# A change to a kernel

A Trainium2 kernel in raw Bass. Each change is traced through the code before it is run; then its result is given, and at the end why.

## The inputs

From the reference program:

~~~python
D_MODEL = 1024
BATCH = 1
SEQ = 256
DEPTH = 1
CHUNK = 64
EPS = 1e-6
GLA_HEADS = 4
GLA_DK = D_MODEL // 2
GLA_DV = D_MODEL
GLA_HK = GLA_DK // GLA_HEADS
GLA_HV = GLA_DV // GLA_HEADS
GLA_GATE_RANK = 16
GLA_GATE_NORMALIZER = 16.0
SSM_EXPAND = 2
SSM_DINNER = SSM_EXPAND * D_MODEL
SSM_HEADDIM = 64
SSM_HEADS = SSM_DINNER // SSM_HEADDIM
SSM_GROUPS = 8
SSM_HPG = SSM_HEADS // SSM_GROUPS
SSM_DSTATE = 128
SSM_CONV = 4
SSM_CONV_DIM = SSM_DINNER + 2 * SSM_GROUPS * SSM_DSTATE
MOE_GROUPS = 4
MOE_EPG = 8
MOE_EXPERTS = MOE_GROUPS * MOE_EPG
MOE_TOPK = 2
MOE_DFF = 256
N_BRANCH = 2
N_MOD = 6
IN_SIZES = (GLA_DK, GLA_DK, GLA_DV, GLA_DV, GLA_GATE_RANK, SSM_DINNER, SSM_CONV_DIM, SSM_HEADS, N_BRANCH * D_MODEL)
D_IN = GLA_DK + GLA_DK + GLA_DV + GLA_DV + GLA_GATE_RANK + SSM_DINNER + SSM_CONV_DIM + SSM_HEADS + N_BRANCH * D_MODEL
kernel_name = 'hybrid_gla_ssd_hmoe_adaln'
~~~

The reference program's inputs, by name, type and shape:

~~~text
x: float32 [1, 256, 1024]
c: float32 [1, 1024]
ada_w: float32 [1, 1024, 6144]
ada_b: float32 [1, 6144]
norm1_g: float32 [1, 1024]
w_in: float32 [1, 1024, 11312]
gla_w_gk2: float32 [1, 16, 512]
gla_b_gk: float32 [1, 512]
gla_norm_g: float32 [1, 256]
conv_w: float32 [1, 4, 4096]
conv_b: float32 [1, 4096]
dt_bias: float32 [1, 32]
a_log: float32 [1, 32]
d_skip: float32 [1, 32]
ssm_norm_g: float32 [1, 2048]
w_oa: float32 [1, 1024, 1024]
w_ob: float32 [1, 2048, 1024]
w_out: float32 [1, 1024, 1024]
norm2_g: float32 [1, 1024]
router_group_w: float32 [1, 1024, 4]
router_group_b: float32 [1, 4]
router_expert_w: float32 [1, 1024, 32]
router_expert_b: float32 [1, 32]
expert_w1: float32 [1, 4, 8, 1024, 256]
expert_w3: float32 [1, 4, 8, 1024, 256]
expert_w2: float32 [1, 4, 8, 256, 1024]
final_norm_g: float32 [1024]
~~~

## The kernel

This version passes the check below. Parts that the changes do not touch are left out, as marked.

~~~python
from contextlib import ExitStack
import concourse.bass as bass
from concourse import mybir
F32, F32R, I32 = mybir.dt.float32, mybir.dt.float32r, mybir.dt.int32
ALU = mybir.AluOpType
ACT = mybir.ActivationFunctionType
AX_X = mybir.AxisListType.X
P = 128
T = 256
TT = T // P
D = 1024
KD = D // P
CH = 64
NC = T // CH
EPS = 1e-6
GH, HK, HV, RANK = 4, 128, 256, 16
SH, SP_, SG, NS = 32, 64, 8, 128
DI = SH * SP_
# ... lines 19 to 24 left out
JOBS = 2 * T // W
OFF = {}
_at = 0
for _n, _w in (("q", 512), ("k", 512), ("v", 1024), ("g", 1024), ("gk", RANK), ("z", DI), ("xbc", CONV_CH),
               ("dt", SH), ("gate", 2 * D)):
    OFF[_n] = _at
    _at += _w
COL, _at = {"conv_w": 0}, 128
for _n, _w in (("conv_b", 32), ("ssm_g", 16), ("norm1", 8), ("norm2", 8), ("ada_b", 48), ("c", 8), ("gla_g", 2)):
# ... lines 34 to 44 stand in the diff
for _n, _i in BLOCKS:
    for _h in range(2):
        PIECES += [(_n, _i, _h, r) for r in range(2 if _n == "ob" else 1)]
PIECE_AT = {p_: i for i, p_ in enumerate(PIECES)}
SPLITS = [p_ for p_ in PIECES if p_[0] != "ada"]
SPLIT_AT = {p_: i for i, p_ in enumerate(SPLITS)}
UNITS = [b_ for b_ in BLOCKS if b_[0] != "ada"]
# ... lines 52 to 70 stand in the diff
        PLAN += [("gO", t, hp) for t in range(TT) for hp in range(2)]
    else:
        PLAN += [("U", _i - 1, c) for c in range(3)] + [(n, _i - 1, t) for n in ("off", "diag") for t in range(TT)]
PLAN += [("unit", "gate", 1)] + [("oaT", i) for i in range(4)] + [("unit", "gate", 2), ("unit", "gate", 3)]
PLAN += [("obT", i) for i in range(8)] + [("gtb", w, h) for w in range(4) for h in range(2)]
PLAN += [("unit", n, i) for n in ("oa", "ob", "out") for i in range(2)]
PLAN += [("x2T", i) for i in range(4)] + ["router", "pos"]
MIX = [n for n in PLAN if n[0] != "unit"]
# ... lines 79 to 81 left out
for _n in PLAN:
    if _n[0] == "unit":
# ... lines 84 to 87 left out
def trunk(nc, x, c, ada_w, ada_b, norm1_g, w_in, gla_w_gk2, gla_b_gk, gla_norm_g, conv_w, conv_b, dt_bias, a_log,
          d_skip, ssm_norm_g, w_oa, w_ob, w_out, norm2_g, router_group_w, router_group_b, router_expert_w,
          router_expert_b, expert_w1, expert_w3, expert_w2, final_norm_g, out):
    with ExitStack() as ctx:
# ... lines 92 to 101 left out
        ring = sb2("ring", SLOTS, KD, HC)
        x_sb = sb2("x_sb", TT, D)
        hT = sb2("hT", KD, T)
# ... lines 105 to 142 left out
        h_f = r_z[:, 0:2048].rearrange("p (k t) -> p k t", k=KD)
# ... lines 144 to 175 left out
        wsm = r_z[:, 2304:2304 + KD * (RANK + SH)].rearrange("p (k n) -> p k n", k=KD)
        gkT, wgk2 = r_z[0:RANK + 1, 2688:2688 + T], r_z[0:RANK + 1, 2944:2944 + 512]
# ... lines 178 to 205 left out
        after = sb("after", P)
# ... lines 207 to 214 left out
        cols = sb("cols", NCOL)
        rows = sb("rows", 3, SH)
# ... lines 217 to 220 left out
        dt, dA, acum, eacum, dend = (dtb[:, i] for i in range(5))
        dt_abs = sb("dt_abs", TT, SH)
        cdec = sb("cdec", NC, SH)
        gdec = sb("gdec", GH, NC)
# ... lines 225 to 228 left out
        ada_last, pool_step = sem("ada_last"), sem("pool_step")
# ... lines 230 to 235 left out
        hi_ok, lo_ok, half_read, ob_read, ada_early, ada_late, h_full, h_hi, m_full, m_hi, ob_hi, oa_hi, h_lo, m_lo = (
            sem(n) for n in ("hi_ok lo_ok half_read ob_read ada_early ada_late h_full h_hi m_full m_hi ob_hi oa_hi h_lo "
# ... lines 238 to 248 left out
        s_stack, s_x, s_small, s_rows, s_wr, s_fng = (sem(n) for n in ("s_stack", "s_x", "s_small", "s_rows", "s_wr", "s_fng"))
# ... lines 250 to 265 left out
        def mix_wait(eng, name):
            bank, b, turn = mix(name)
            eng.wait_ge(bank_full[b], turn + 1)
            return bank
        def mix_used(name):
            return bank_free[mix(name)[1]]
        def mix_taken(eng, name):
            _, b, turn = mix(name)
            eng.wait_ge(bank_free[b], turn + 1)
        def unit(name, half):
            n = 2 * UNITS.index(name) + half
            return ps[n % 4], n % 4, n // 4
        def unit_wait(eng, name, half):
            bank, b, turn = unit(name, half)
            eng.wait_ge(bank_full[b], turn + 1)
            return bank
        def unit_used(name, half):
            return bank_free[unit(name, half)[1]]
        def unit_taken(eng, name, half):
            _, b, turn = unit(name, half)
            eng.wait_ge(bank_free[b], turn + 1)
        def piece_used(eng, p_):
            kind, i, h, r = p_
            if kind == "ada":
                modulated(eng, i, h)
            elif p_ in HALVES:
                eng.wait_ge(half_read, HALVES.index(p_) + 1)
            elif p_ in OB_FIRST:
                eng.wait_ge(ob_read, OB_FIRST.index(p_) + 1)
            else:
                unit_wait(eng, (kind, i), h)
# ... lines 297 to 303 left out
        def loaded(eng, p_):
            n = PIECE_AT[p_]
            eng.wait_ge(slot_full[n % LOADS], 16 * (n // LOADS + 1))
        def wait_turn(eng, sems, i, c, per=1):
            v = (i + (c // len(sems) + 1)) * per
            if not isinstance(v, int) or v > 0:
                eng.wait_ge(sems[c % len(sems)], v)
        def wait_item(eng, one, i, c, n=4):
            v = i * n + (c + 1)
            if not isinstance(v, int) or v > 0:
                eng.wait_ge(one, v)
        def col(name, i=0, n=1):
            return cols[:, COL[name] + i:COL[name] + i + n]
        def heads(ap):
            return ap.rearrange("p (h q) -> p h q", q=SP_)
        def over(ap, n):
            return ap.unsqueeze(len(ap.shape)).to_broadcast([*ap.shape, n])
        w_in2, ada2 = w_in[0], ada_w[0]
        y_rows = nc.dram_tensor("y_rows", [(E + JOBS) * W, D], F32, kind="Internal").ap()
        def piece_src(kind, i, h, r):
            w, at = {"ada": (ada2, 0), "oa": (w_oa[0], 0), "ob": (w_ob[0], 0), "out": (w_out[0], 0)}.get(
# ... lines 325 to 335 stand in the diff
            pieces = [("ada", i, h, 0) for h in range(2)]
            acc = [ada_acc[:, i % 2, h * HC:(h + 1) * HC] for h in range(2)]
            if eng is nc.gpsimd:
                for h in range(2):
                    loaded(eng, pieces[h])
                    w = slot_of(pieces[h])
                    for dst, a_, b_, op in ((w, w, over(cact[:], HC), ALU.mult), (w[:, 0:4], w[:, 0:4], w[:, 4:8], ALU.add),
                                            (w[:, 0:2], w[:, 0:2], w[:, 2:4], ALU.add)):
                        ada_steps[0] += 1
                        eng.tensor_tensor(dst, a_, b_, op).then_inc(pool_step, 1)
                        eng.wait_ge(pool_step, ada_steps[0])
                    eng.tensor_tensor(acc[h], w[:, 0], w[:, 1], ALU.add).then_inc(ADA_SEM[i], 1)
                return
            for k in range(KD):
                for h in range(2):
                    if k == 0:
                        loaded(eng, pieces[h])
                        ins = eng.tensor_scalar(acc[h], slot_of(pieces[h])[:, k], cact[:, k:k + 1], None, ALU.mult)
                    else:
                        eng.wait_ge(chain_step[h], dve_steps[h])
                        ins = eng.scalar_tensor_tensor(acc[h], slot_of(pieces[h])[:, k], cact[:, k:k + 1], acc[h],
                                                       ALU.mult, ALU.add)
                    if k < KD - 1:
                        ins.then_inc(chain_step[h], 1)
                        dve_steps[h] += 1
                    else:
                        ins.then_inc(ADA_SEM[i], 1)
        block = ctx.enter_context(nc.Block())
        @block.sync
        def _(sp):
# ... lines 366 to 372 left out
            sp.dma_start(wsm[:, :, 0:RANK], w_in2[:, OFF["gk"]:OFF["gk"] + RANK].rearrange("(k p) n -> p k n", p=P)
                         ).then_inc(s_small, 16)
            sp.dma_start(wsm[:, :, RANK:], w_in2[:, OFF["dt"]:OFF["dt"] + SH].rearrange("(k p) n -> p k n", p=P)
                         ).then_inc(s_small, 16)
            sp.dma_start(wgk2[0:RANK, :], gla_w_gk2[0]).then_inc(s_small, 16)
            sp.dma_start(wgk2[RANK:RANK + 1, :], gla_b_gk).then_inc(s_small, 16)
            for i, v in enumerate((dt_bias, a_log, d_skip)):
                sp.dma_start(rows[:, i, :], v[0].partition_broadcast(P)).then_inc(s_rows, 16)
# ... lines 381 to 447 left out
        def _(pool):
            n = [0]
            def link(ins):
                n[0] += 1
                ins.then_inc(s_pool, 1)
                pool.wait_ge(s_pool, n[0])
# ... lines 454 to 472 left out
            link(nc.gpsimd.affine_select(out=earlier[:], in_=earlier[:], compare_op=ALU.is_ge, fill=0.0, base=-1,
                                         pattern=[[1, P]], channel_multiplier=-1))
            link(nc.gpsimd.iota(count[:], pattern=[[1, W + 1]], base=0, channel_multiplier=0,
                                allow_small_or_imprecise_dtypes=True))
            link(nc.gpsimd.iota(w_down[:], pattern=[[-1, 8]], base=8, channel_multiplier=0,
# ... lines 478 to 484 stand in the diff
            for i in range(4):
                for t in range(TT):
                    mix_taken(pool, ("tr", i, t))
            for j in range(4):
                b = j % 2
                if j == 0:
                    for name in [("gU", NC - 1, 0), ("gU", NC - 1, 1), ("cb", 0), ("cb", 1)]:
                        mix_wait(pool, name)
                if j >= 2:
                    for t in range(TT):
                        mix_wait(pool, ("diag", j - 2, t))
                    mix_wait(pool, ("U", j - 2, 2))
                src = xs[:, :, j * 512:(j + 1) * 512]
                for t in range(TT):
# ... lines 499 to 502 left out
                    nc.gpsimd.tensor_tensor(heads(src[:, t]), heads(src[:, t]), over(rows[:, 2, h], SP_),
# ... lines 504 to 523 left out
        def _(act):
            n = [0]
            def link(ins):
                n[0] += 1
                ins.then_inc(s_act, 1)
                act.wait_ge(s_act, n[0])
            split = [0]
            def before(name):
                while split[0] < min(PIECES_OF[name] + AHEAD, len(SPLITS)):
                    p_ = SPLITS[split[0]]
                    split[0] += 1
                    loaded(act, p_)
                    n_split = SPLIT_AT[p_]
                    if n_split >= HIGHS:
                        piece_used(act, SPLITS[n_split - HIGHS])
                    nc.scalar.copy(high_of(p_), slot_of(p_)).then_inc(hi_ok, 1)
            act.wait_ge(s_x, 16)
            for t in range(TT):
                ins = nc.scalar.activation(hT[:].rearrange("p k t -> p (k t)")[:, t * D:(t + 1) * D], x_sb[:, t], ACT.Square,
                                           accum_out=st[:, t:t + 1])
                ins.then_inc(x_sq, 1)
            mix_taken(act, "cols")
            nc.scalar.activation(cact[:], col("c", 0, 8), ACT.Silu).then_inc(cact_done, 1)
            for i in range(4):
# ... lines 548 to 562 stand in the diff
                    return xsT[:, i % 2, a:a + 2]
                return (BT if i < 6 else CT)[:, 4 * (i % 2) + a:4 * (i % 2) + a + 2]
            def conv_silu(g):
                act.wait_ge(conv_done, g + 1)
                if 4 <= g < 8:
                    mix_wait(act, ("tr", g // 2 - 2, 1))
                nc.scalar.activation(silu_out(g), acc_cv[:, g % 2], ACT.Silu).then_inc(silu_done, 1)
            for i in range(8):
                for half in range(2):
                    g = 2 * i + half
                    before((("xbc", i), half))
                    bank = unit_wait(act, ("xbc", i), half)
                    if g >= 2:
                        act.wait_ge(conv_done, g - 1)
                    nc.scalar.copy(u_cv[:, g % 2].rearrange("p a t -> p (a t)"), bank[:]).then_inc(
# ... lines 578 to 583 stand in the diff
                        bank = mix_wait(act, ("tr", i - 1, t))
                        dst = xs[:, t, (i - 1) * 512:i * 512] if i <= 4 else Btm[:, t, (i - 5) * 512:(i - 4) * 512]
                        nc.scalar.copy(dst, bank[:]).then_inc(mix_used(("tr", i - 1, t)), 1)
            conv_silu(15)
            for t in range(TT):
# ... lines 589 to 591 left out
            for t in range(TT):
                act.wait_ge(gk_in, t + 1)
                link(nc.scalar.activation(gk_abs, gk_abs, ACT.Exp, scale=-1.0))
                nc.scalar.activation(gk_sp, gk_abs, ACT.Ln, bias=1.0).then_inc(gk_l, 1)
            before("acum")
            mix_taken(act, "acum")
            nc.scalar.activation(dend, dend, ACT.Exp)
            nc.scalar.activation(eacum, acum, ACT.Exp)
            nc.scalar.activation(cdec[:], cdec[:], ACT.Exp).then_inc(eac_done, 1)
            for t in range(TT):
                before(("gsuf", t))
                bank = mix_wait(act, ("gsuf", t))
                if t:
                    act.wait_ge(kdec_done, t)
                nc.scalar.activation(gsuf_e, bank[:], ACT.Exp, scale=1.0 / 16).then_inc(mix_used(("gsuf", t)), 1)
            before("gdec")
            bank = mix_wait(act, "gdec")
            nc.scalar.activation(gdec[:].rearrange("p h c -> p (h c)"), bank[:, 0:GH * NC], ACT.Exp,
                                 scale=1.0 / 16).then_inc(mix_used("gdec"), 1)
# ... lines 611 to 615 left out
            for i in range(2):
# ... lines 617 to 620 left out
                for j in range(4):
                    before(("arow", i, j))
                    mix_taken(act, ("arow", i, j))
                link(nc.scalar.activation(M[:, i], M[:, i], ACT.Abs))
                nc.scalar.activation(M[:, i], M[:, i], ACT.Exp, scale=-1.0).then_inc(L_done, 1)
# ... lines 626 to 631 left out
            def gla_squares():
                for t in range(TT):
                    for hp in range(2):
                        before(("gO", t, hp))
                        bank = mix_wait(act, ("gO", t, hp))
                        for a in range(2):
                            if t or hp or a:
                                act.wait_ge(gO_sq, 4 * t + 2 * hp + a)
                            nc.scalar.activation(sq[:], bank[:, a * HV:(a + 1) * HV], ACT.Square,
                                                 accum_out=gss[:, 0, t, 2 * hp + a:2 * hp + a + 1]).then_inc(gO_sq, 1)
# ... lines 642 to 662 left out
            for i in range(4):
# ... lines 664 to 671 left out
                if i == 1:
                    for j in range(4):
                        before(("oaT", j))
                        bank = mix_wait(act, ("oaT", j))
# ... lines 676 to 680 left out
            for i in range(8):
                before(("obT", i))
                bank = mix_wait(act, ("obT", i))
# ... lines 684 to 698 left out
            for i in range(4):
                before(("x2T", i))
                bank = mix_wait(act, ("x2T", i))
# ... lines 702 to 707 left out
            nc.scalar.activation(rt[:, 0, :, 0:4], rt[:, 0, :, 0:4], ACT.Exp).then_inc(rt_e, 1)
            act.wait_ge(rt_in2, 1)
            nc.scalar.activation(rt[:, 12, :, 0:1], rt[:, 12, :, 0:1], ACT.Exp).then_inc(rt_e2, 1)
# ... lines 711 to 788 left out
        def _(dve):
            n = [0]
            def link(ins):
                n[0] += 1
                ins.then_inc(s_dve, 1)
                dve.wait_ge(s_dve, n[0])
            def rstd(ap, width):
# ... lines 796 to 799 left out
                link(nc.vector.tensor_scalar(m, ap, 1.0 / width, EPS, ALU.mult, ALU.add))
                link(nc.vector.tensor_scalar(s.bitcast(I32), m.bitcast(I32), 1, None, ALU.logical_shift_right))
                link(nc.vector.tensor_scalar(y.bitcast(I32), s.bitcast(I32), -1.0, float(0x5F3759DF), ALU.mult, ALU.add))
                for step in range(3):
                    link(nc.vector.tensor_tensor(s, y, y, ALU.mult))
                    link(nc.vector.scalar_tensor_tensor(s, s, -0.5, m, ALU.mult, ALU.mult))
                    link(nc.vector.scalar_tensor_tensor(y if step < 2 else ap, s, 1.5, y, ALU.add, ALU.mult))
            split = [0]
            def before(name):
                while split[0] < min(PIECES_OF[name] + AHEAD, len(SPLITS)):
                    p_ = SPLITS[split[0]]
                    split[0] += 1
                    dve.wait_ge(hi_ok, split[0])
                    nc.vector.tensor_tensor(low_of(p_), slot_of(p_), high_of(p_).bitcast(F32), ALU.subtract).then_inc(
                        lo_ok, 1)
            def modulation_out(i):
                before(("ada", i))
                bank = mix_wait(dve, ("ada", i))
                nc.vector.tensor_tensor(mod[:, 4 * i:4 * i + 4], bank[:, 0:4], col("ada_b", 4 * i, 4), ALU.add).then_inc(
                    mix_used(("ada", i)), 1)
            nc.vector.memset(gkT, 1.0).then_inc(ones_done, 1)
            nc.vector.memset(st[:, 12:13], 0.0).then_inc(hid_done, 1)
            bank = mix_wait(dve, "cols")
            nc.vector.tensor_copy(cols[:], bank[:, 0:NCOL]).then_inc(mix_used("cols"), 1)
            mix_taken(dve, "cols")
            dve.wait_ge(x_sq, TT)
            rstd(st[:, 0:TT], D)
# ... lines 827 to 833 stand in the diff
                nc.vector.tensor_tensor(mod[:, 4 * i:4 * i + 4], bank[:, 0:4], col("ada_b", 4 * i, 4), ALU.add).then_inc(
                    mix_used(("ada", i)), 1)
                mix_taken(dve, ("ada", i))
            link(nc.vector.scalar_tensor_tensor(mod[:, 8:16], mod[:, 8:16], 1.0, col("norm1", 0, 8), ALU.add, ALU.mult))
            for i in range(4):
                mix_taken(dve, ("xT", i))
            for k in range(KD):
                nc.vector.tensor_scalar(h_f[:, k], hT[:, k], mod[:, 8 + k:9 + k], mod[:, k:k + 1], ALU.mult,
                                        ALU.add).then_inc(h_full, 1)
            for i in range(4):
                dve.wait_ge(h_hi, i + 1)
# ... lines 845 to 866 stand in the diff
                    dve.wait_ge(silu_done, g - 1)
                u, acc = u_cv[:, g % 2], acc_cv[:, g % 2]
                for tap in range(TAPS):
                    for a in range(2):
                        m = 2 * g + a
                        w = col("conv_w", (TAPS - 1 - tap) * 32 + m)
                        if tap == 0:
                            ins = nc.vector.tensor_scalar(acc[:, a], u[:, a], w, col("conv_b", m), ALU.mult, ALU.add)
                        else:
                            dve.wait_ge(conv_step, step - 1)
                            ins = nc.vector.scalar_tensor_tensor(acc[:, a, tap:], u[:, a, 0:T - tap], w,
                                                                 acc[:, a, tap:], ALU.mult, ALU.add)
                        if tap < TAPS - 1:
                            ins.then_inc(conv_step, 1)
                            step += 1
                        elif a == 0:
                            ins.then_inc(conv_step, 1)
                            step += 1
                        else:
# ... lines 886 to 894 stand in the diff
            nc.vector.tensor_copy(dend, bank[:, 64:128].rearrange("p (t h) -> p t h", t=TT))
            nc.vector.tensor_copy(cdec[:].rearrange("p c h -> p (c h)"), bank[:, 128:256]).then_inc(mix_used("acum"), 1)
            mix_taken(dve, "acum")
            for t in range(TT):
                before(("gklin", t))
                bank = mix_wait(dve, ("gklin", t))
                nc.vector.tensor_copy(gk_ls[:, t], bank[:]).then_inc(mix_used(("gklin", t)), 1)
                mix_taken(dve, ("gklin", t))
                nc.vector.scalar_tensor_tensor(gk_abs, gk_ls[:, t], -1.0, gk_ls[:, t], ALU.mult, ALU.max).then_inc(gk_in, 1)
# ... lines 904 to 918 stand in the diff
                    for j in range(4):
# ... lines 920 to 927 stand in the diff
                for j in range(4):
                    before(("arow", t, j))
                    bank = mix_wait(dve, ("arow", t, j))
# ... lines 931 to 936 stand in the diff
                dve.wait_ge(L_done, t + 1)
# ... lines 938 to 943 stand in the diff
                for hp in range(2):
                    before(("gU", c_, hp))
                    bank = mix_wait(dve, ("gU", c_, hp))
                    if c_:
                        mix_taken(dve, ("gU", c_ - 1, hp))
                    for a in range(2):
                        h = 2 * hp + a
# ... lines 951 to 953 left out
                        else:
                            ins = nc.vector.scalar_tensor_tensor(gla_st[:, c_, h], gla_st[:, c_ - 1, h],
                                                                 gdec[:, h, c_:c_ + 1], u, ALU.mult, ALU.add)
                    ins.then_inc(mix_used(("gU", c_, hp)), 1)
# ... lines 958 to 961 left out
            for t in range(TT):
                for hp in range(2):
                    before(("gO", t, hp))
                    bank = mix_wait(dve, ("gO", t, hp))
                    dve.wait_ge(gO_sq, 4 * t + 2 * hp + 2)
                    rstd(gss[:, 0, t, 2 * hp:2 * hp + 2], HV)
                    for a in range(2):
                        h = 2 * hp + a
# ... lines 970 to 972 left out
                    ins.then_inc(mix_used(("gO", t, hp)), 1)
            dve.wait_ge(eac_done, 1)
            for j in range(4):
                hs = slice(8 * j, 8 * j + 8)
                for c_ in range(3):
                    before(("U", j, c_))
                    bank = mix_wait(dve, ("U", j, c_))
                    if c_ == 0:
                        ins = nc.vector.tensor_copy(r_pv[:, 0], bank[:])
                    else:
                        link(nc.vector.tensor_tensor(heads(r_pv[:, c_]), heads(r_pv[:, c_ - 1]), over(cdec[:, c_, hs], SP_),
                                                     ALU.mult))
                        ins = nc.vector.tensor_tensor(r_pv[:, c_], r_pv[:, c_], bank[:], ALU.add)
                    ins.then_inc(mix_used(("U", j, c_)), 1)
                    mix_taken(dve, ("U", j, c_))
                dve.wait_ge(skip_done, 2 * j + 2)
                for t in range(TT):
                    lo = CH if t == 0 else 0
                    before(("off", j, t))
                    off = mix_wait(dve, ("off", j, t))
                    nc.vector.tensor_tensor(heads(y_off[lo:, t]), heads(off[lo:, :]), over(eacum[lo:, t, hs], SP_),
                                            ALU.mult).then_inc(mix_used(("off", j, t)), 1)
                for t in range(TT):
                    lo = CH if t == 0 else 0
                    before(("diag", j, t))
                    dg = mix_wait(dve, ("diag", j, t))
                    nc.vector.tensor_tensor(y_tmp[:, t], dg[:], xs[:, t, j * 512:(j + 1) * 512], ALU.add).then_inc(
                        mix_used(("diag", j, t)), 1)
# ... lines 1001 to 1007 left out
            for i in range(4):
                before(("oaT", i))
                mix_wait(dve, ("oaT", 3))
# ... lines 1011 to 1016 left out
                ins.then_inc(mix_used(("oaT", i)), 1)
# ... lines 1018 to 1024 left out
            for i in range(8):
                before(("obT", i))
                bank = mix_wait(dve, ("obT", i))
# ... lines 1028 to 1032 left out
                ins.then_inc(mix_used(("obT", i)), 1)
# ... lines 1034 to 1036 left out
            for w in range(4):
# ... lines 1038 to 1042 left out
                for h in range(2):
                    before(("gtb", w, h))
                    bank = mix_wait(dve, ("gtb", w, h))
# ... lines 1046 to 1051 left out
            for name in ("oa", "ob"):
                for i in range(2):
                    for h in range(2):
# ... lines 1055 to 1061 left out
                        else:
                            link(nc.vector.tensor_tensor(m_tmp, bank[:], gateT[:, KD + m:KD + m + 2].rearrange(
                                "p m t -> p (m t)"), ALU.mult))
                            nc.vector.tensor_tensor(dst, dst, m_tmp, ALU.add).then_inc(m_full, 1)
# ... lines 1066 to 1083 left out
            for t in range(TT):
                link(nc.vector.scalar_tensor_tensor(h2[:, t], x_sb[:, t], st[:, 2 + t:3 + t], s2b, ALU.mult, ALU.mult))
                nc.vector.tensor_tensor(h2[:, t], h2[:, t], sh2b, ALU.add).then_inc(x2n_done, 1)
            mix_wait(dve, ("x2T", 3))
# ... lines 1088 to 1092 left out
            bank = mix_wait(dve, "router")
            dve.wait_ge(s_wr, 64)
            nc.vector.tensor_tensor(lg, bank[:, 0:TT * 36].rearrange("p (t n) -> p t n", t=TT),
                                    rb.unsqueeze(1).to_broadcast([P, TT, 36]), ALU.add).then_inc(mix_used("router"), 1)
# ... lines 1097 to 1127 left out
            nc.vector.tensor_tensor(mask.rearrange("p t (g e) -> p t g e", g=4), over(R[2][:, :, 0:4], EG),
                                    R[19].unsqueeze(2).to_broadcast([P, TT, 4, EG]), ALU.mult).then_inc(mask_ok, 1)
            before("pos")
            bank = mix_wait(dve, "pos")
# ... lines 1132 to 1142 left out
            nc.vector.tensor_tensor(fold[:], ident[:, 0:CH], ident[:, CH:P], ALU.add).then_inc(fold_ok, 1)
# ... lines 1144 to 1244 left out
            for t in range(TT):
# ... lines 1246 to 1250 left out
                nc.vector.tensor_tensor(x_sb[:, t], x_sb[:, t], y_two[:, t, 0], ALU.add).then_inc(y_sum, 1)
# ... lines 1252 to 1258 left out
        def _(pe):
            def begin(name):
                bank, b, turn = mix(name)
                if turn:
                    pe.wait_ge(bank_free[b], turn)
                return bank
            def full(name):
                return bank_full[mix(name)[1]]
            def mm(o, l, r, start=True, stop=True):
                return nc.tensor.matmul(o, l, r, start=start, stop=stop)
            def modulation(i):
                modulated(pe, i)
                bank = begin(("ada", i))
                for m in range(4):
                    ins = mm(bank[:, m:m + 1], ada_acc[:, i % 2, m * P:(m + 1) * P], ones[:, 0:1])
                ins.then_inc(full(("ada", i)), 1)
            def split_product(o, l, r, start, stop):
                for n_, (a_, b_) in enumerate(((0, 0), (0, 1), (1, 0))):
                    ins = mm(o, l[a_], r[b_], start and n_ == 0, stop and n_ == 2)
# ... lines 1278 to 1281 left out
            def bank_of(u, half):
                bank, b, turn = unit(u, half)
# ... lines 1284 to 1286 left out
            def channel_major(u, src):
                n_r = 2 if u[0] == "ob" else 1
                for half in range(2):
                    bank, done = bank_of(u, half)
                    for a in range(2):
                        for r in range(n_r):
                            w = parts((*u, half, r))
                            for k in range(KD):
                                ins = split_product(bank[:, a * T:(a + 1) * T], [v[:, k, a * P:(a + 1) * P] for v in w],
                                                    [v[:, r * KD + k] for v in src], r == 0 and k == 0,
                                                    r == n_r - 1 and k == KD - 1)
                            if a == 1:
                                ins.then_inc(done if r == n_r - 1 else ob_read, 1)
            def token_major(u, src):
                for half in range(2):
                    w = parts((*u, half, 0))
                    for t in range(TT):
                        bank, done = bank_of(u, t)
                        for k in range(KD):
                            ins = split_product(bank[:, half * HC:(half + 1) * HC], [v[:, k, t * P:(t + 1) * P] for v in src],
                                                [v[:, k] for v in w], k == 0, k == KD - 1)
# ... lines 1308 to 1313 left out
            def transposed(name, pieces, rows=P):
                bank = begin(name)
# ... lines 1316 to 1319 left out
                ins.then_inc(full(name), 1)
            pe.wait_ge(s_stack, 16 * 8)
            pe.wait_ge(s_const, 1)
            bank = begin("cols")
            nc.tensor.transpose(bank[:, 0:P], stackA, ident[:])
            nc.tensor.transpose(bank[:, P:NCOL], stackB[0:NCOL - P, :], ident[0:NCOL - P, 0:NCOL - P]).then_inc(
                full("cols"), 1)
            pe.wait_ge(xn_done, TT)
            for i in range(4):
                transposed(("xT", i), [xn[:, t, (2 * i + a) * P:(2 * i + a + 1) * P] for a in range(2) for t in range(TT)])
# ... lines 1330 to 1347 stand in the diff
                    for t in range(TT):
                        transposed(("tr", i - 1, t), [src[:, m, t * P:(t + 1) * P] for m in range(4)])
# ... lines 1350 to 1356 stand in the diff
                mm(bank[:, t * SH:(t + 1) * SH], upto[:], dA[:, t])
                mm(bank[:, 64 + t * SH:64 + (t + 1) * SH], after[:], dA[:, t])
                for a in range(2):
                    ins = mm(bank[:, 128 + (2 * t + a) * SH:128 + (2 * t + a + 1) * SH], inch[:, a], dA[:, t])
            ins.then_inc(full("acum"), 1)
# ... lines 1362 to 1368 stand in the diff
            bank = begin("gdec")
            for h in range(GH):
                for t in range(TT):
                    at = h * NC + 2 * t
                    ins = mm(bank[:, at:at + 2], gk_ls[:, t, h * HK:(h + 1) * HK], inch[:, :, 0])
            ins.then_inc(full("gdec"), 1)
            def rows_of_sums(t):
                pe.wait_ge(rhs_done, t + 1)
# ... lines 1377 to 1385 stand in the diff
                bank = begin(("cb", t))
                for a in range(2):
                    cs = slice(t * P + a * CH, t * P + (a + 1) * CH)
                    for g in range(SG):
                        ins = mm(bank[a * CH:(a + 1) * CH, g * CH:(g + 1) * CH], BT[:, g, cs], CT[:, g, cs])
                ins.then_inc(full(("cb", t)), 1)
            def gla_updates(c_):
                t, lo = c_ // 2, (c_ % 2) * CH
                for hp in range(2):
                    bank = begin(("gU", c_, hp))
                    for a in range(2):
                        h = 2 * hp + a
                        ins = mm(bank[:, a * HV:(a + 1) * HV], k_tm[lo:lo + CH, t, h * HK:(h + 1) * HK],
                                 v_tm[lo:lo + CH, t, h * HV:(h + 1) * HV])
                    ins.then_inc(full(("gU", c_, hp)), 1)
            def gla_outputs():
                for t in range(TT):
                    for hp in range(2):
                        bank = begin(("gO", t, hp))
                        for a in range(2):
                            c_ = 2 * t + a
                            for b in range(2):
                                h = 2 * hp + b
                                mix_taken(pe, ("gU", c_, hp))
                                ins = mm(bank[a * CH:(a + 1) * CH, b * HV:(b + 1) * HV], qT[:, h, c_ * CH:(c_ + 1) * CH],
                                         gla_st[:, c_, h])
                        ins.then_inc(full(("gO", t, hp)), 1)
            def ssd(j):
                pe.wait_ge(xdd_done, 2 * (j + 1))
                for c_ in range(3):
                    t, lo = c_ // 2, (c_ % 2) * CH
                    bank = begin(("U", j, c_))
                    for a in range(2):
                        g = 2 * j + a
                        ins = mm(bank[:, a * 256:(a + 1) * 256], Btm[lo:lo + CH, t, g * NS:(g + 1) * NS],
                                 xdd[lo:lo + CH, j % 2, t, a * 256:(a + 1) * 256])
                    ins.then_inc(full(("U", j, c_)), 1)
                for t in range(TT):
                    bank = begin(("off", j, t))
                    for b in range(2):
# ... lines 1426 to 1428 left out
                        mix_taken(pe, ("U", j, c_ - 1))
                        for a in range(2):
                            g = 2 * j + a
                            ins = mm(bank[b * CH:(b + 1) * CH, a * 256:(a + 1) * 256], CT[:, g, c_ * CH:(c_ + 1) * CH],
                                     r_pv[:, c_ - 1, a * 256:(a + 1) * 256])
                    ins.then_inc(full(("off", j, t)), 1)
                for t in range(TT):
                    mix_taken(pe, ("cb", t))
                    bank = begin(("diag", j, t))
                    for b in range(2):
                        part = slice(b * CH, (b + 1) * CH)
                        for h in range(8):
                            ins = mm(bank[part, h * SP_:(h + 1) * SP_], M[part, t, 8 * j + h],
                                     xdt[part, j % 2, t, h * SP_:(h + 1) * SP_])
                    ins.then_inc(full(("diag", j, t)), 1)
# ... lines 1444 to 1449 stand in the diff
                            unit_taken(pe, name, t)
                for c_ in (2 * i, 2 * i + 1):
                    gla_updates(c_)
            for i in range(4):
                project(("z", i))
# ... lines 1455 to 1460 left out
            for i in range(4):
# ... lines 1462 to 1464 left out
                if i == 1:
                    for t in range(TT):
                        for hp in range(2):
                            mix_taken(pe, ("gO", t, hp))
# ... lines 1469 to 1476 left out
            for w in range(4):
                for h in range(2):
                    pe.wait_ge(diag_done, 2 * w + h + 1)
                    mm(begin(("gtb", w, h))[:], ones[:], diag[:, h]).then_inc(full(("gtb", w, h)), 1)
            for i in range(4):
                mix_taken(pe, ("oaT", i))
            for i in range(2):
                project(("oa", i), oa_parts)
            for i in range(8):
                mix_taken(pe, ("obT", i))
# ... lines 1487 to 1496 left out
            for i in range(4):
                mix_taken(pe, ("x2T", i))
            pe.wait_ge(s_wr, 64)
            bank = begin("router")
            for t in range(TT):
                for k in range(KD):
                    ins = mm(bank[:, t * 36:(t + 1) * 36], hT[:, k, t * P:(t + 1) * P], wr[:, k], k == 0, k == KD - 1)
            ins.then_inc(full("router"), 1)
# ... lines 1505 to 1510 left out
            mm(bank[:, 2 * E:3 * E], ones[:], mask[:, 1], False, True).then_inc(full("pos"), 1)
# ... lines 1512 to 1614 left out
~~~

## The check

Each version is built for the chip and then run in the instruction-level simulator with its race detector on. The run must end, and the outputs must be finite and agree with the reference within bounds. A version can fail by a data race, a semaphore race, a deadlock, NaN or inf, wrong values, a read of memory that it has not written, or a refusal by the build. The simulator fills memory that was never written with NaN and refuses most reads of bytes that still belong to an earlier tile.

## Change 1, to the kernel above

~~~diff
--- before.py
+++ after.py
@@ -34,11 +34,13 @@
     COL[_n] = _at
     _at += _w
 NCOL = _at
-ADA_AFTER = {("xbc", 1): 4, ("xbc", 2): 5, ("xbc", 4): 6, ("xbc", 5): 7, ("xbc", 7): 8, ("k", 0): 9, ("q", 0): 10,
-             ("v", 0): 11}
+ADA_LOAD = {("xbc", 0): 4, ("xbc", 2): 5, ("xbc", 4): 6, ("xbc", 6): 7, ("k", 0): 8, ("q", 0): 9, ("v", 0): 10,
+            ("v", 1): 11}
+ADA_AFTER = {("xbc", 2): 4, ("xbc", 4): 5, ("xbc", 6): 6, ("k", 0): 7, ("q", 0): 8, ("v", 0): 9, ("v", 1): 10,
+             ("g", 0): 11}
 BLOCKS = [("ada", i) for i in range(4)]
 for _b in [("xbc", i) for i in range(8)] + [("k", 0), ("q", 0), ("v", 0), ("v", 1), ("g", 0), ("g", 1)]:
-    BLOCKS += [_b] + ([("ada", ADA_AFTER[_b])] if _b in ADA_AFTER else [])
+    BLOCKS += [_b] + ([("ada", ADA_LOAD[_b])] if _b in ADA_LOAD else [])
 BLOCKS += [(_n, i) for _n in ("z", "gate") for i in range(4)]
 BLOCKS += [(_n, i) for _n in ("oa", "ob", "out") for i in range(2)]
 PIECES = []
@@ -52,19 +54,19 @@
 TOKEN_MAJOR = ("k", "v", "g", "z", "out")
 HALVES = [p_ for p_ in SPLITS if p_[0] in TOKEN_MAJOR and p_[2] == 0]
 OB_FIRST = [p_ for p_ in SPLITS if p_[0] == "ob" and p_[3] == 0]
-PLAN = ["cols"] + [("xT", i) for i in range(4)] + [("ada", i) for i in range(4)] + ["small"]
+PLAN = ["cols"] + [("xT", i) for i in range(4)] + [("ada", i) for i in range(4)]
 for _i in range(8):
-    PLAN += [("unit", "xbc", _i)]
+    PLAN += [("unit", "xbc", _i)] + ["small"] * (_i == 0)
     if 1 <= _i <= 6:
         PLAN += [("tr", _i - 1, 0), ("tr", _i - 1, 1)]
     PLAN += [("ada", ADA_AFTER["xbc", _i])] if ("xbc", _i) in ADA_AFTER else []
-PLAN += [("unit", "k", 0), ("ada", 9), "acum", ("gklin", 0), ("gklin", 1)]
-PLAN += [("unit", "q", 0), ("ada", 10), ("gsuf", 0), ("gsuf", 1), "gdec"]
+PLAN += [("unit", "k", 0), ("ada", 7), "acum", ("gklin", 0), ("gklin", 1)]
+PLAN += [("unit", "q", 0), ("ada", 8), ("gsuf", 0), ("gsuf", 1), "gdec"]
 for _i in range(2):
-    PLAN += [("unit", "v", _i)] + [("ada", 11)] * (_i == 0) + [("arow", _i, j) for j in range(4)]
+    PLAN += [("unit", "v", _i)] + [("ada", 9 + _i)] + [("arow", _i, j) for j in range(4)]
 PLAN += [("cb", 0), ("cb", 1)]
 for _i in range(2):
-    PLAN += [("unit", "g", _i)] + [("gU", c, hp) for c in (2 * _i, 2 * _i + 1) for hp in range(2)]
+    PLAN += [("unit", "g", _i)] + [("ada", 11)] * (_i == 0) + [("gU", c, hp) for c in (2 * _i, 2 * _i + 1) for hp in range(2)]
 for _i in range(5):
     PLAN += [("unit", "z", _i) if _i < 4 else ("unit", "gate", 0)]
     if _i == 0:
@@ -325,11 +327,11 @@
                 kind, (w_in2, OFF.get(kind, 0)))
             at += i * CW + h * HC
             return w[r * D:(r + 1) * D, at:at + HC].rearrange("(k p) n -> p k n", p=P)
-        ADA_SEM = [ada_early] * 4 + [ada_late] * 5 + [ada_last] * 3
-        ADA_FROM = [0] * 4 + [4] * 5 + [9] * 3
+        ADA_SEM = [ada_early, ada_late, ada_early, ada_early] + [ada_late] * 5 + [ada_last] * 3
+        ADA_TURN = [0, 0, 1, 2, 1, 2, 3, 4, 5, 0, 1, 2]
         ada_steps, dve_steps = [0], [0, 0]
         def modulated(eng, i, h=1):
-            eng.wait_ge(ADA_SEM[i], 2 * (i - ADA_FROM[i]) + h + 1)
+            eng.wait_ge(ADA_SEM[i], 2 * ADA_TURN[i] + h + 1)
         def modulate(eng, i):
             if i >= 2:
                 mix_wait(eng, ("ada", i - 2))
@@ -478,7 +480,7 @@
                                 allow_small_or_imprecise_dtypes=True))
             nc.gpsimd.tensor_tensor(upto1[:], upto[:, 0:CH], upto[:, CH:P], ALU.add).then_inc(s_const, 1)
             pool.wait_ge(cact_done, 1)
-            for i in range(4, 9):
+            for i in (1, 4, 5, 6, 7, 8):
                 modulate(nc.gpsimd, i)
             pool.wait_ge(eac_done, 1)
             pool.wait_ge(s_rows, 48)
@@ -548,15 +550,10 @@
                 bank = mix_wait(act, ("xT", i))
                 nc.scalar.copy(hT[:, 2 * i:2 * i + 2].rearrange("p k t -> p (k t)"), bank[:]).then_inc(
                     mix_used(("xT", i)), 1)
+            before("cols")
             for i in range(4):
                 act.wait_ge(h_full, 2 * i + 2)
                 nc.scalar.copy(h_parts[0][:, 2 * i:2 * i + 2], h_f[:, 2 * i:2 * i + 2]).then_inc(h_hi, 1)
-            before("small")
-            act.wait_ge(s_rows, 48)
-            nc.scalar.activation(rows[:, 1, :], rows[:, 1, :], ACT.Exp).then_inc(a_exp, 1)
-            act.wait_ge(sm_done, 1)
-            link(nc.scalar.activation(dt_abs[:], dt_abs[:], ACT.Exp, scale=-1.0))
-            nc.scalar.activation(dt_abs[:], dt_abs[:], ACT.Ln, bias=1.0).then_inc(dt_sp, 1)
             def silu_out(g):
                 i, a = g // 2, 2 * (g % 2)
                 if i < 4:
@@ -578,6 +575,13 @@
                         unit_used(("xbc", i), half), 1)
                     if g:
                         conv_silu(g - 1)
+                if i == 0:
+                    before("small")
+                    act.wait_ge(s_rows, 48)
+                    nc.scalar.activation(rows[:, 1, :], rows[:, 1, :], ACT.Exp).then_inc(a_exp, 1)
+                    act.wait_ge(sm_done, 1)
+                    link(nc.scalar.activation(dt_abs[:], dt_abs[:], ACT.Exp, scale=-1.0))
+                    nc.scalar.activation(dt_abs[:], dt_abs[:], ACT.Ln, bias=1.0).then_inc(dt_sp, 1)
                 if 1 <= i <= 6:
                     for t in range(TT):
                         before(("tr", i - 1, t))
@@ -827,7 +831,7 @@
             for t in range(TT):
                 nc.vector.tensor_scalar(xn[:, t], x_sb[:, t], st[:, t:t + 1], None, ALU.mult).then_inc(xn_done, 1)
             dve.wait_ge(cact_done, 1)
-            for i in range(4):
+            for i in (0, 2, 3):
                 modulate(nc.vector, i)
             for i in range(4):
                 bank = mix_wait(dve, ("ada", i))
@@ -845,22 +849,25 @@
                 ks = slice(2 * i, 2 * i + 2)
                 nc.vector.tensor_tensor(h_parts[1][:, ks], h_f[:, ks], h_parts[0][:, ks].bitcast(F32), ALU.subtract
                                         ).then_inc(h_lo, 1)
-            before("small")
-            bank = mix_wait(dve, "small")
-            dve.wait_ge(ones_done, 1)
-            nc.vector.tensor_copy(gkT[0:RANK, :], bank[0:RANK, 0:T])
-            dve.wait_ge(s_rows, 48)
-            nc.vector.tensor_tensor(dt, bank[:, T:T + TT * SH].rearrange("p (t h) -> p t h", t=TT),
-                                    rows[:, 0:1, :].to_broadcast([P, TT, SH]), ALU.add).then_inc(mix_used("small"), 1)
-            mix_taken(dve, "small")
-            nc.vector.scalar_tensor_tensor(dt_abs[:], dt, -1.0, dt, ALU.mult, ALU.max).then_inc(sm_done, 1)
-            dve.wait_ge(dt_sp, 1)
-            link(nc.vector.scalar_tensor_tensor(dt, dt, 0.0, dt_abs[:], ALU.max, ALU.add))
-            dve.wait_ge(a_exp, 1)
-            nc.vector.scalar_tensor_tensor(dA, dt, -1.0, rows[:, 1:2, :].to_broadcast([P, TT, SH]), ALU.mult,
-                                           ALU.mult).then_inc(dA_done, 1)
+            def small_out():
+                before("small")
+                bank = mix_wait(dve, "small")
+                dve.wait_ge(ones_done, 1)
+                nc.vector.tensor_copy(gkT[0:RANK, :], bank[0:RANK, 0:T])
+                dve.wait_ge(s_rows, 48)
+                nc.vector.tensor_tensor(dt, bank[:, T:T + TT * SH].rearrange("p (t h) -> p t h", t=TT),
+                                        rows[:, 0:1, :].to_broadcast([P, TT, SH]), ALU.add).then_inc(mix_used("small"), 1)
+                mix_taken(dve, "small")
+                nc.vector.scalar_tensor_tensor(dt_abs[:], dt, -1.0, dt, ALU.mult, ALU.max).then_inc(sm_done, 1)
+                dve.wait_ge(dt_sp, 1)
+                link(nc.vector.scalar_tensor_tensor(dt, dt, 0.0, dt_abs[:], ALU.max, ALU.add))
+                dve.wait_ge(a_exp, 1)
+                nc.vector.scalar_tensor_tensor(dA, dt, -1.0, rows[:, 1:2, :].to_broadcast([P, TT, SH]), ALU.mult,
+                                               ALU.mult).then_inc(dA_done, 1)
             step = 0
             for g in range(16):
+                if g == 2:
+                    small_out()
                 before((("xbc", g // 2), g % 2))
                 unit_taken(dve, ("xbc", g // 2), g % 2)
                 if g >= 2:
@@ -886,9 +893,7 @@
                             ins.then_inc(conv_done, 1)
                 if g % 2 and ("xbc", g // 2 - 1) in ADA_AFTER:
                     modulation_out(ADA_AFTER["xbc", g // 2 - 1])
-            modulation_out(8)
-            modulate(nc.vector, 9)
-            modulation_out(9)
+            modulation_out(7)
             before("acum")
             bank = mix_wait(dve, "acum")
             nc.vector.tensor_copy(acum, bank[:, 0:64].rearrange("p (t h) -> p t h", t=TT))
@@ -904,15 +909,14 @@
                 dve.wait_ge(gk_l, t + 1)
                 nc.vector.scalar_tensor_tensor(gk_ls[:, t], gk_ls[:, t], 0.0, gk_sp, ALU.min, ALU.subtract
                                                ).then_inc(gk_done, 1)
-            modulate(nc.vector, 10)
-            before(("gsuf", 1))
-            modulation_out(10)
+            modulate(nc.vector, 9)
+            modulation_out(8)
             for t in range(TT):
                 mix_taken(dve, ("gsuf", t))
                 before((("k", 0), t))
                 unit_taken(dve, ("k", 0), t)
                 nc.vector.tensor_tensor(k_tm[:, t], k_tm[:, t], gsuf_e, ALU.mult).then_inc(kdec_done, 1)
-            modulate(nc.vector, 11)
+            modulate(nc.vector, 10)
             dve.wait_ge(s_const, 1)
             for t in range(TT):
                 if t:
@@ -920,8 +924,8 @@
                         mix_wait(dve, ("arow", t - 1, j))
                 nc.vector.tensor_tensor(rhsL, over(dA[:, t], CH), upto1[:].unsqueeze(1).to_broadcast([P, SH, CH]),
                                         ALU.mult).then_inc(rhs_done, 1)
+                modulation_out(9 + t)
                 if t == 0:
-                    modulation_out(11)
                     dve.wait_ge(silu_done, 16)
                     for tt in range(TT):
                         mix_taken(dve, ("tr", 5, tt))
@@ -931,6 +935,7 @@
                     ins = nc.vector.tensor_tensor(M[:, t, 8 * j:8 * j + 8], bank[:].rearrange("p (h s) -> p h s", s=CH),
                                                   over(acum[:, t, 8 * j:8 * j + 8], CH), ALU.subtract)
                     ins.then_inc(mix_used(("arow", t, j)), 1)
+            modulate(nc.vector, 11)
             for t in range(TT):
                 before(("cb", t))
                 bank = mix_wait(dve, ("cb", t))
@@ -938,6 +943,7 @@
                 Mt = M[:, t].rearrange("p (g r) s -> p g r s", g=SG)
                 cb = bank[:].rearrange("p (g s) -> p g s", g=SG).unsqueeze(2).to_broadcast([P, SG, 4, CH])
                 nc.vector.tensor_tensor(Mt, Mt, cb, ALU.mult).then_inc(mix_used(("cb", t)), 1)
+            modulation_out(11)
             dve.wait_ge(rows_zeroed, 16 * (JOBS * W // P))
             mix_taken(dve, "gdec")
             for c_ in range(NC):
@@ -1330,18 +1336,19 @@
             for i in range(4):
                 modulation(i)
             pe.wait_ge(h_full, KD)
-            pe.wait_ge(s_small, 64)
-            bank = begin("small")
-            for k in range(KD):
-                mm(bank[0:RANK, 0:T], wsm[:, k, 0:RANK], h_f[:, k], k == 0, k == KD - 1)
-            for t in range(TT):
-                for k in range(KD):
-                    ins = mm(bank[:, T + t * SH:T + (t + 1) * SH], h_f[:, k, t * P:(t + 1) * P], wsm[:, k, RANK:], k == 0,
-                             k == KD - 1)
-            ins.then_inc(full("small"), 1)
             pe.wait_ge(h_lo, 4)
             for i in range(8):
                 project(("xbc", i))
+                if i == 0:
+                    pe.wait_ge(s_small, 64)
+                    bank = begin("small")
+                    for k in range(KD):
+                        mm(bank[0:RANK, 0:T], wsm[:, k, 0:RANK], h_f[:, k], k == 0, k == KD - 1)
+                    for t in range(TT):
+                        for k in range(KD):
+                            ins = mm(bank[:, T + t * SH:T + (t + 1) * SH], h_f[:, k, t * P:(t + 1) * P], wsm[:, k, RANK:], k == 0,
+                                     k == KD - 1)
+                    ins.then_inc(full("small"), 1)
                 if 1 <= i <= 6:
                     pe.wait_ge(silu_done, 2 * i)
                     src = xsT[:, (i - 1) % 2] if i <= 4 else BT[:, 4 * (i - 5):4 * (i - 4)]
@@ -1350,7 +1357,7 @@
                 if ("xbc", i) in ADA_AFTER:
                     modulation(ADA_AFTER["xbc", i])
             project(("k", 0))
-            modulation(9)
+            modulation(7)
             pe.wait_ge(dA_done, 1)
             bank = begin("acum")
             for t in range(TT):
@@ -1362,7 +1369,7 @@
             for t in range(TT):
                 mm(begin(("gklin", t))[:], gkT[:, t * P:(t + 1) * P], wgk2).then_inc(full(("gklin", t)), 1)
             project(("q", 0))
-            modulation(10)
+            modulation(8)
             pe.wait_ge(gk_done, TT)
             for t in range(TT):
                 mm(begin(("gsuf", t))[:], after[:], gk_ls[:, t]).then_inc(full(("gsuf", t)), 1)
@@ -1377,9 +1384,10 @@
                 for j in range(4):
                     mm(begin(("arow", t, j))[:], same[:], rhsL[:, 8 * j:8 * j + 8]).then_inc(full(("arow", t, j)), 1)
             project(("v", 0))
-            modulation(11)
+            modulation(9)
             rows_of_sums(0)
             project(("v", 1))
+            modulation(10)
             rows_of_sums(1)
             pe.wait_ge(silu_done, 16)
             for t in range(TT):
@@ -1444,6 +1452,7 @@
             for i in range(2):
                 project(("g", i))
                 if i == 0:
+                    modulation(11)
                     pe.wait_ge(kdec_done, TT)
                     for name in (("v", 0), ("v", 1)):
                         for t in range(TT):
~~~

### Trace

1. The hunks in order.
 - Constants: `ADA_LOAD` orders the loads and `ADA_AFTER` orders the use.
 - `PLAN`: "small" follows unit xbc 0; ada 4 to 11 move.
 - `ADA_SEM` and `ADA_TURN`: ada 1 moves to `ada_late`.
 - Pool modulates 1, 4 to 8. ACT gains `before("cols")`, and its small part moves behind xbc 0.
 - DVE modulates 0, 2, 3; `small_out` runs at g == 2; the `modulation_out` and `modulate` calls for 7 to 11 are re-placed.
 - PE: small goes behind `project(("xbc", 0))`, and modulations 4 to 11 shift.

2. Does each semaphore have one incrementing engine and the right count? `ada_early` takes 0, 2, 3 from DVE, turns 0, 1, 2. `ada_late` takes 1, 4, 5, 6, 7, 8 from Pool, turns 0 to 5. `ada_last` takes 9, 10, 11 from DVE, turns 0, 1, 2. `2 * ADA_TURN[i] + h + 1` gives 3 and 4 for ada 4, which is Pool's second block. For ada 3 it gives 5 and 6, which is DVE's third. Each table matches the order in which the engine's loop visits the blocks.

3. `ada_acc[:, i % 2]` now changes writer. Ada 1 is written by Pool, and ada 3 by DVE into the same half. `modulate` opens with `mix_wait(eng, ("ada", i - 2))`, so DVE waits for PE's matmuls of ada 1, and these waited for Pool through `modulated(pe, i)`. The pairs 2→4 and 3→5 (DVE to Pool), 7→9 and 8→10 (Pool to DVE) close by the same line. `chain_step` still gains 7 per half per DVE block, counted by `dve_steps`, so skipping block 1 shifts nothing.

4. Does `MIX` match the PE's `begin` order? From `PLAN`: cols, xT 0-3, ada 0-3, small, tr 0, tr 1, ada 4, tr 2, tr 3, ada 5, tr 4, tr 5, ada 6, ada 7, acum, gklin, ada 8, gsuf, gdec, ada 9, arow 0, ada 10, arow 1, cb, ada 11, gU. PE issues ada 4 after xbc 2's transposes, 5 after xbc 4's and 6 after xbc 6's. Then 7 follows k, 8 follows q, 9 follows v 0, 10 follows v 1, and 11 follows g 0. The lists agree.

5. First trips around small. PE runs xbc 0, then small. ACT copies g = 0 and g = 1, runs `conv_silu(0)` (needs `conv_done` 1, from DVE's g = 0), then `before("small")`, the row Exp, and `wait_ge(sm_done, 1)`. DVE finishes g = 0 and 1, needing those two copies, and enters `small_out` at g == 2. Its `before("small")` needs `hi_ok`, which ACT has already issued. It raises `sm_done`; ACT raises `dt_sp`; DVE raises `dA_done`. No cycle. DVE's g = 2 then waits `silu_done` 1, which is already issued. The copy of small is released before tr (1, 1), which with four mix banks is its next turn.

6. Does `before("cols")` block ACT ahead of `h_hi`? "cols" heads `PLAN`, so it asks for `AHEAD` split pieces, the number the old `before("small")` asked for. Those pieces load behind ada 0 to 3 (pieces 0-7), with ada 4 (10, 11) between xbc 0 and xbc 1. Ada 0, 2, 3 are consumed by DVE before it waits on `h_hi`. Ada 1 and 4 are consumed by Pool, which needs only `cact_done` and PE's ada 2. PE's modulations need ACT only for the xT copies, which are issued earlier. `SLOTS` and `AHEAD` are left out. A cycle through the loads needs a ring so short that a look-ahead load waits for xbc 0 itself, for example 4 slots with a look-ahead of 3 or more. Nothing printed shows that.

7. Middle trips. At g = 7 DVE runs `modulation_out(4)`; PE's ada 4 comes after xbc 2. g = 11 gives 5, g = 15 gives 6. Pool's `modulate` 6 waits for ada 4 full, 7 for ada 5, 8 for ada 6. PE asks for them after xbc 6, k 0 and q 0. Each dependency points backward in PE order, so Pool never waits for something behind its own result.

8. The k and q stage. `modulation_out(7)` waits for k 0, the same split count as the old `modulation_out(9)`. `modulate(nc.vector, 9)` needs ada 7 full, already passed. It runs before `modulation_out(8)`, whose `before` pulls pieces loaded behind ada 9, so the slots of ada 9 are free by then. `modulate(nc.vector, 10)` needs ada 8 full, after q 0. PE reaches `modulation(10)` after v 1, later.

9. The v and g stage. t = 0: rhs, then `modulation_out(9)`; PE does v 0, ada 9, then rows_of_sums(0), which needs `rhs_done` 1, already issued. t = 1: DVE waits the four arow 0, writes `rhsL`, and waits for ada 10. PE has arow 0, v 1, ada 10 in that order, and DVE released the arow 0 banks. ACT can reach v 1, since arow 0 is taken. `modulate(11)` comes after both arow trips and needs ada 9 full. Could the arow look-ahead need the slots of ada 11 first? Load order is v 1, ada 11, g 0, g 1. With 8 slots, g 1 reuses the slots of ada 10, already modulated; with 6, those of v 1. Only a 4-slot ring with a look-ahead beyond 2, or 6 slots with a look-ahead beyond 4, would close a cycle, and the sizes are not printed.

10. `modulation_out(11)` waits for PE's g 0. Does PE's g 0 need anything DVE issues later? Its splits have the same count as gU, which DVE would ask for next anyway, and its banks are emptied by ACT. Between the call and gU, DVE signals nothing that PE or ACT needs. The cb release comes earlier. It closes, with ACT's lines 626 to 631 left out.

11. Do the moved small matmuls read bytes overwritten meanwhile? They read `h_f`, `r_z[:, 0:2048]`, and `wsm`, `r_z[:, 2304:2688]`. Formerly xbc 0's completion implied that small was done; now ACT's `u_cv` copies, DVE's `acc_cv` and the first `xsT` writes may overlap small in time. A race arises only if one of these lies in `r_z`. Their definitions are in omitted lines. The printed contents of `r_z` (`h_f`, `wsm`, `gkT`, `wgk2`) are all projection scratch, and `gkT` is written by `small_out` outside `wsm`. No printed overlap exists, so this stays a risk rather than a finding.

12. Is `mod` complete for its readers? `mod[:, 8:16]` comes from ada 2 and 3, both handled in the opening loop with `mix_taken`. PE's h_f is guarded by `h_full` KD and `h_lo` 4. Columns from ada 4 to 11 are written before DVE reaches the gU updates and the `("gate", i)` work.

13. Weighing. Counts, turn tables, bank order and accumulator reuse all agree, and no cycle appears on printed lines. The riskiest new access is PE reading `h_f` for small after xbc 0, beside the convolution writes. Next is DVE overwriting Pool's half of `ada_acc` for ada 3, closed by `mix_wait(eng, ("ada", i - 2))`. The forecast is a pass, with the hidden layout and ring sizes as the remaining doubt.

Verdict before the run: it passes the check (chance of passing: 77 in 100).

### Result

The version passed the check.

## Why change 1 passed

A near version deadlocked:

~~~text
DeadlockException: Deadlock detected!
simulate(): machine quiescent with 12 timeline(s) still parked — deadlock:
  Core 0: DVE waits for PE, PE waits for ACT, ACT waits for DVE.
  The program has branches, so an instruction said to be still to come may never run.
  Core 0: DVE is stuck at I-2105 (TensorTensor, kernel.py:935): bank_full6 (Sem147) is 10 and must be >= 11. PE I-4678 (Matmult, kernel.py:1275) would add 1, but PE is stuck at it; 17 more instructions would add to it.
[cut]
~~~

From that version to this one:

~~~diff
--- before.py
+++ after.py
@@ -925,6 +925,6 @@
                 nc.vector.tensor_tensor(rhsL, over(dA[:, t], CH), upto1[:].unsqueeze(1).to_broadcast([P, SH, CH]),
                                         ALU.mult).then_inc(rhs_done, 1)
+                modulation_out(9 + t)
                 if t == 0:
-                    modulation_out(9)
                     dve.wait_ge(silu_done, 16)
                     for tt in range(TT):
@@ -937,5 +937,4 @@
                     ins.then_inc(mix_used(("arow", t, j)), 1)
             modulate(nc.vector, 11)
-            modulation_out(10)
             for t in range(TT):
                 before(("cb", t))
~~~

The easiest place to break was the emptying of ada 10's PSUM bank. In `MIX`, ada 10 has index 38 and `("arow", 1, 3)` has index 42. With four mix banks in rotation, both fall on the same bank, with turns 9 and 10. PE's `begin` waits `pe.wait_ge(bank_free[b], turn)`, so arow (1, 3) cannot start until DVE has emptied ada 10. The line `modulation_out(9 + t)` does that before DVE reads any arow 1 bank.

The near version called `modulation_out(10)` only after the arow loop of t = 1 and after `modulate(nc.vector, 11)`. DVE then waited for arow (1, 3) while PE waited for the release behind that wait. The message fits: `bank_full6` is 10 and must be 11, exactly index 42's turn, and DVE is stuck at the subtract into `M`. The stuck Matmult is likely the arow (1, 3) one, issued through `mm`. The message routes PE's wait through ACT; likely that is because ACT also increments this shared `bank_free`, but its later increments lie behind DVE. The text is cut there. For t = 0, ada 9 (33) and arow (0, 3) (37) pair the same way, and both versions empty ada 9 first. The rule comes from the code.

The trace in hindsight. The forecast was right. The "Only" in step 9 is too narrow: with 8 slots and a look-ahead beyond 6, the load of z 1 would also wait for the slots of ada 11. Steps 4 and 9 carried it: the `MIX` order matches PE's, and DVE empties ada 10 before the arow 1 reads. Step 9 never says that arow (1, 3) takes ada 10's bank, which is the reason why that placement matters; it tests ring slots instead. Step 5 did make this bank-turn check, for small (index 9) and tr (1, 1) (index 13). Steps 6 and 9 left ring size and look-ahead open, step 10 the omitted ACT lines, and step 11 the layout of `r_z`. The pass settles these for the simulator only; behaviour on a chip was not run.

To carry over. When a change moves a result into a rotating list of PSUM banks, find the entry four places later here and check that the consumer empties the moved result before it waits for that entry.
